# A change to a kernel

A Trainium2 kernel in Tile for eight cores. Each change is traced through the code before it is run; then its result is given, and at the end why.

## The inputs

From the reference program:

~~~python
D_MODEL = 2048
BATCH = 1
SEQ = 1024
DEPTH = 1
CHUNK = 64
EPS = 1e-6
S5_WIDTH = D_MODEL // 2
S5_GROUP = 16
S5_GROUPS = S5_WIDTH // S5_GROUP
S5_STATE = 64
S5_DT_MIN = 1e-3
S5_DT_MAX = 1e-1
RET_HEADS = 8
RET_WIDTH = D_MODEL // 2
RET_V_HEAD = RET_WIDTH // RET_HEADS
RET_QK_HEAD = RET_V_HEAD // 2
RET_QK = RET_HEADS * RET_QK_HEAD
ROPE_BASE = 10000.0
COL_SIZES = (S5_WIDTH, S5_WIDTH, RET_QK, RET_QK, RET_WIDTH, RET_WIDTH, D_MODEL, D_MODEL)
IN_COLS = 2 * S5_WIDTH + 2 * RET_QK + 2 * RET_WIDTH + 2 * D_MODEL
SPLIT_IDX = (S5_WIDTH,
             2 * S5_WIDTH,
             2 * S5_WIDTH + RET_QK,
             2 * S5_WIDTH + 2 * RET_QK,
             2 * S5_WIDTH + 2 * RET_QK + RET_WIDTH,
             2 * S5_WIDTH + 2 * RET_QK + 2 * RET_WIDTH,
             2 * S5_WIDTH + 2 * RET_QK + 2 * RET_WIDTH + D_MODEL)
kernel_name = "hybrid_s5_retention_gated_block"
_drawn_inputs = setup_float32
def setup_float32(seed: int = 0) -> dict:
    key = jax.random.key(0)
    ks = jax.random.split(key, 20)
    f32 = jnp.float32
    nrm = lambda k, s: jax.random.normal(k, s, f32)
    x = nrm(ks[0], (BATCH, SEQ, D_MODEL))
    norm_pre = 1.0 + 0.01 * nrm(ks[1], (DEPTH, D_MODEL))
    w_in = nrm(ks[2], (DEPTH, D_MODEL, IN_COLS)) * D_MODEL ** -0.5
    lam_re = -0.5 + 0.01 * nrm(ks[3], (DEPTH, S5_GROUPS, S5_STATE))
    lam_im = (math.pi * jnp.arange(S5_STATE, dtype=f32))[None, None, :] + 0.01 * nrm(ks[4], (DEPTH, S5_GROUPS, S5_STATE))
    log_step = jax.random.uniform(ks[5], (DEPTH, S5_GROUPS), f32, math.log(S5_DT_MIN), math.log(S5_DT_MAX))
    s5_b_re = nrm(ks[6], (DEPTH, S5_GROUPS, S5_STATE, S5_GROUP)) * (2 * S5_GROUP) ** -0.5
    s5_b_im = nrm(ks[7], (DEPTH, S5_GROUPS, S5_STATE, S5_GROUP)) * (2 * S5_GROUP) ** -0.5
    s5_c_re = nrm(ks[8], (DEPTH, S5_GROUPS, S5_GROUP, S5_STATE)) * (2 * S5_STATE) ** -0.5
    s5_c_im = nrm(ks[9], (DEPTH, S5_GROUPS, S5_GROUP, S5_STATE)) * (2 * S5_STATE) ** -0.5
    s5_d = nrm(ks[10], (DEPTH, S5_WIDTH))
    w_glu = nrm(ks[11], (DEPTH, S5_WIDTH, S5_WIDTH)) * S5_WIDTH ** -0.5
    b_glu = 0.01 * nrm(ks[12], (DEPTH, S5_WIDTH))
    w_proj_s5 = nrm(ks[13], (DEPTH, S5_WIDTH, D_MODEL)) * S5_WIDTH ** -0.5
    w_proj_ret = nrm(ks[14], (DEPTH, RET_WIDTH, D_MODEL)) * RET_WIDTH ** -0.5
    w_out = nrm(ks[15], (DEPTH, D_MODEL, D_MODEL)) * D_MODEL ** -0.5
    norm_post = 1.0 + 0.01 * nrm(ks[16], (DEPTH, D_MODEL))
    return {"x": x, "norm_pre": norm_pre, "w_in": w_in, "lam_re": lam_re, "lam_im": lam_im,
            "log_step": log_step, "s5_b_re": s5_b_re, "s5_b_im": s5_b_im, "s5_c_re": s5_c_re,
            "s5_c_im": s5_c_im, "s5_d": s5_d, "w_glu": w_glu, "b_glu": b_glu,
            "w_proj_s5": w_proj_s5, "w_proj_ret": w_proj_ret, "w_out": w_out, "norm_post": norm_post}
def setup_float32(seed=0):
    import zlib
    import numpy as np
    out = dict(_drawn_inputs(seed))
    spreads = {}
    factors = {'norm_pre': 10.707,
     'lam_re': 64.0,
     'lam_im': 17.397,
     'log_step': 18.164,
     's5_b_re': 34.561,
     's5_b_im': 33.483,
     's5_c_re': 34.828,
     's5_c_im': 35.524,
     'b_glu': 28.37,
     'norm_post': 46.858}
    for name, (base, spread) in spreads.items():
        noise = np.random.default_rng([zlib.crc32(name.encode()), seed]).standard_normal(out[name].shape)
        drawn = base * np.exp(spread * noise) if base else spread * noise
        out[name] = __import__('jax').numpy.asarray(drawn.astype(out[name].dtype))
    for name, factor in factors.items():
        out[name] = (out[name] * factor).astype(out[name].dtype)
    return out
def setup_inputs():
    return {k: jnp.asarray(v).astype(jnp.bfloat16) for k, v in setup_float32(0).items()}
~~~

## The kernel

This version passes the check below. Parts that the changes do not touch are left out, as marked.

~~~python
import math
import numpy as np
import ml_dtypes
import concourse.bass as bass
from concourse import mybir
from concourse.libnrt import CoreAddress, get_dma_mask_from_physical
from concourse.replica_groups import logical_to_physical_core_id
BF = mybir.dt.bfloat16
F32 = mybir.dt.float32
AF = mybir.ActivationFunctionType
OP = mybir.AluOpType
AX = mybir.AxisListType
G8 = [list(range(8))]
CORES = ("core_a", "core_b", "hbm")
EPS = 1e-6
MAGIC = 12582912.0
TWO_PI = 2.0 * math.pi
C1 = 6.28125
C2 = float(np.float32(TWO_PI - 6.28125))
C3 = float(TWO_PI - 6.28125 - C2)
INV2PI = 1.0 / TWO_PI
KV = list(range(9)) + list(range(7, -1, -1))
NK = len(KV)
def input_shard_spec():
    return {
        "lam_re": (None, CORES, None),
        "lam_im": (None, CORES, None),
        "log_step": (None, CORES),
        "s5_b_re": (None, CORES, None, None),
        "s5_b_im": (None, CORES, None, None),
        "s5_c_re": (None, CORES, None, None),
        "s5_c_im": (None, CORES, None, None),
        "s5_d": (None, CORES),
        "w_glu": (None, None, CORES),
        "b_glu": (None, CORES),
        "w_proj_s5": (None, None, CORES),
        "w_proj_ret": (None, None, CORES),
        "w_out": (None, None, CORES),
        "norm_post": (None, CORES),
    }
def _consts():
    p = np.arange(128)
    cb = np.zeros((128, 2432), np.float32)
    cb[:, 0:128] = np.eye(128)
    perm = np.zeros((128, 128))
    for base in (0, 64):
        for d in range(32):
            perm[base + d + 32, base + d] = -1.0
            perm[base + d, base + d + 32] = 1.0
    cb[:, 128:256] = perm
    cb[:, 256:384] = 1.0 / 128.0
    inv = 10000.0 ** (-np.arange(0, 64, 2, dtype=np.float64) / 64)
    ang = inv[(p % 32)][:, None] * np.arange(1024)[None, :]
    sc = np.where(p < 64, 1.0, 0.125)[:, None]
    cb[:, 384:1408] = np.cos(ang) * sc
    cb[:, 1408:2432] = np.sin(ang) * sc
    g = np.log1p(-np.exp2(-5.0 - np.arange(8)))
    i = np.arange(128)
    hb = np.zeros((8, 128, 256), np.float32)
    same = (i[:, None] // 64) == (i[None, :] // 64)
    dist = np.abs(i[:, None] - i[None, :])
    keep = same | (i[:, None] < i[None, :])
    for h in range(8):
        hb[h, :, 0:128] = np.where(keep, np.exp(dist * g[h]), 0.0)
        hb[h, :, 128:256] = np.exp((i + 1.0) * g[h])[None, :]
    hf = np.zeros((8, 128, 2), np.float32)
    for h in range(8):
        hf[h, :, 0] = np.exp((127.0 - i) * g[h])
        hf[h, :, 1] = np.exp(128.0 * g[h])
    cf = np.zeros((128, 4 + NK + 128), np.float32)
    cf[:, 0] = np.where(p < 64, math.pi / 2, 0.0)
    cf[:, 1] = np.where(p < 64, 0.0, -math.pi / 2)
    cf[:, 2] = np.where(p < 64, 1.0, -1.0)
    cf[:, 3] = EPS
    cf[:, 4:4 + NK] = np.array(KV)[None, :]
    cf[:, 4 + NK:] = np.arange(128)[None, :]
    bf = ml_dtypes.bfloat16
    return cb.astype(bf), hb.astype(bf), hf, cf
def kernel(tc, ins, outs):
    nc = tc.nc
    out = outs[0]
    cb_np, hb_np, hf_np, cf_np = _consts()
    cb_d = nc.inline_tensor(cb_np, name="cst_common")
    hb_d = nc.inline_tensor(hb_np, name="cst_head_b")
    hf_d = nc.inline_tensor(hf_np, name="cst_head_f")
    cf_d = nc.inline_tensor(cf_np, name="cst_f")
    sy, sc, ve, gp, te = nc.sync, nc.scalar, nc.vector, nc.gpsimd, nc.tensor
    with tc.sbuf_pool(name="sb", bufs=1) as sb, tc.psum_pool(name="ps", bufs=8) as pp:
        cnt = [0]
        TAGS = dict(
            w4=(5, "w_u w_qk w_v w_zs w_zr w_glu w_ps w_pr w_o0 w_o1"),
            w8=(4, "w_gs w_gr g_all0 g_all1 m_all0 m_all1"),
            hT=(4, "hT0 hT1 hT2 hT3 m_all2 m_all3 fa_c fa_d"),
            s4=(7, "bb x_my h_my hT_my ta tb argc kc ct_t st_t vv vt wv ort st trig x_res fa0 fa1 fa2 fa3"),
            s2=(8, "kth kzz kph kphr ktmp snk mt junk2 bba uT qk u2 gT zs_s zr_s qs_ k0 qx pm stb osq gsig kzt cw sw"),
            s1=(3, "c_s m0 m1 m2 m3 m4"),
            s1b=(4, "gm f0 f1 f2 f3 f4 ft jk"),
            pz=(5, "qj p_w pj_w kt zr yr ys"),
        )
        tag_of = {n: (t, b) for t, (b, ns) in TAGS.items() for n in ns.split()}
        def S(shape, dt, name):
            cnt[0] += 1
            if name in tag_of:
                t, b = tag_of[name]
                return sb.tile(shape, dt, name="%s_%d" % (name, cnt[0]), tag=t, bufs=b)
            return sb.tile(shape, dt, name=name)
        def bank(dt=F32):
            cnt[0] += 1
            return pp.tile([128, 512] if dt == F32 else [128, 1024], dt, name="b%d" % cnt[0], tag="bank")
        def after(inst, prev):
            tc.add_manual_dep(inst.ins, prev.ins.name, mybir.DependencyInfo(mybir.DependencyClass.Sync, mybir.DependencyReason.DATA), reason="load order")
            return inst
        with tc.manual_schedule(engines={mybir.EngineType.PE, mybir.EngineType.Activation, mybir.EngineType.DVE, mybir.EngineType.SP, mybir.EngineType.Pool}):
            pid = sy.partition_id()
            x_my = S([128, 2048], BF, "x_my")
            for n in range(2):
                sy.dma_start(out=x_my[:, n * 1024:(n + 1) * 1024], in_=ins["x"][0, bass.ds(pid * 128, 128), n * 1024:(n + 1) * 1024])
            warm = S([128, 2], F32, "warm")
            ve.memset(warm[:], 1.0)
            sc.activation(out=warm[:, 1:2], in_=warm[:, 0:1], func=AF.Sqrt)
            cb = S([128, 384], BF, "cb")
            sy.dma_start(out=cb[:], in_=cb_d[:, 0:384])
            ident, perm, ones = cb[:, 0:128], cb[:, 128:256], cb[:, 256:384]
            npre = S([16, 128], BF, "npre")
            sy.dma_start(out=npre[:], in_=ins["norm_pre"][0].rearrange("(k p) -> k p", p=128))
            cf = S([128, 4 + NK + 128], F32, "cf")
            sy.dma_start(out=cf[:], in_=cf_d[:])
            lamn = S([8, 4, 64], BF, "lamn")
            lsb = S([128, 8], BF, "lsb")
            sc.dma_start(out=lamn[:, 0, :], in_=ins["lam_re"][0])
            sc.dma_start(out=lamn[:, 2, :], in_=ins["lam_im"][0])
            sc.dma_start(out=lsb[:], in_=ins["log_step"][0:1, :].broadcast_to([128, 8]))
            cn = S([128, 4, 64], BF, "cn")
            sc.dma_start(out=cn[:, 0, :], in_=ins["s5_c_re"][0].rearrange("g h p -> (g h) p"))
            sc.dma_start(out=cn[:, 2, :], in_=ins["s5_c_im"][0].rearrange("g h p -> (g h) p"))
            w = ins["w_in"][0].rearrange("(k p) c -> p k c", p=128)
            w_u = S([128, 16, 128], BF, "w_u")
            w_qk = S([128, 16, 128], BF, "w_qk")
            w_v = S([128, 16, 128], BF, "w_v")
            def load_a(k0_, k1_, dep=None):
                ks = slice(k0_, k1_)
                for t, c, off, width in ((w_u, 0, 0, 128), (w_qk, 0, 2048, 64), (w_qk, 64, 2560, 64), (w_v, 0, 3072, 128)):
                    d = sy.dma_start(out=t[:, ks, c:c + width], in_=w[:, ks, bass.ds(pid * width + off, width)])
                    if dep is not None:
                        after(d, dep)
            load_a(0, 4)
            load_a(4, 8)
            bre = S([128, 8, 16], BF, "bre")
            bim = S([128, 8, 16], BF, "bim")
            for t, nm in ((bre, "s5_b_re"), (bim, "s5_b_im")):
                for hf_ in (0, 64):
                    sy.dma_start(out=t[hf_:hf_ + 64], in_=ins[nm][0].rearrange("g p h -> p g h"))
            def wcols(name, off, width, dep=None):
                t = S([128, 16, width], BF, name)
                d = sy.dma_start(out=t[:], in_=w[:, :, bass.ds(pid * width + off, width)])
                if dep is not None:
                    after(d, dep)
                return t
            eps = cf[:, 3:4]
            junk2 = S([128, 1024], BF, "junk2")
            junk = S([128, 1024], BF, "junk2")
            ssq = S([128, 4], F32, "ssq")
            for n in range(2):
                c0 = n * 1024
                sc.activation(out=junk[:, n * 512:(n + 1) * 512], in_=x_my[:, c0:c0 + 512], func=AF.Square, accum_out=ssq[:, n:n + 1])
                ve.scalar_tensor_tensor(out=junk2[:, n * 512:(n + 1) * 512], in0=x_my[:, c0 + 512:c0 + 1024], scalar=1.0, in1=x_my[:, c0 + 512:c0 + 1024],
                                        op0=OP.mult, op1=OP.mult, accum_out=ssq[:, 2 + n:3 + n])
            npT = bank(BF)
            te.transpose(out=npT[:, 0:16], in_=npre[:], identity=ident[0:16, 0:16])
            rst = S([128, 3], F32, "rst")
            ve.tensor_reduce(out=rst[:, 0:1], in_=ssq[:], axis=AX.X, op=OP.add)
            gpre = S([128, 16], F32, "gpre")
            ve.tensor_copy(out=gpre[:], in_=npT[:, 0:16])
            sc.activation(out=rst[:, 1:2], in_=rst[:, 0:1], func=AF.Sqrt, bias=eps, scale=1.0 / 2048)
            ve.reciprocal(out=rst[:, 2:3], in_=rst[:, 1:2])
            h_my = S([128, 2048], BF, "h_my")
# ... lines 177 to 182 left out
            PIECES = ((0, 2), (2, 4), (4, 8), (8, 12), (12, 16))
            NP = len(PIECES)
            def scale_h(eng, c0, c1):
                if eng is sc:
                    sc.activation(out=h_my[:, c0:c1], in_=x_my[:, c0:c1], func=AF.Copy, scale=rst[:, 2:3])
                else:
                    ve.tensor_scalar(out=h_my[:, c0:c1], in0=x_my[:, c0:c1], scalar1=rst[:, 2:3], scalar2=None, op0=OP.mult)
            scale_h(ve, 0, 512)
            scale_h(sc, 1024, 1536)
            scale_h(ve, 512, 1024)
            scale_h(sc, 1536, 2048)
            cc_cm = tc.collective(replica_groups=G8, shared_outs=[t[:] for t in hTq + g_all + yr_all + ys_all], sems=NP + 7)
            cc = cc_cm.__enter__()
            evac = []
            tb_ = []
            for (k0_, k1_) in PIECES:
                nk = k1_ - k0_
                pb = bank(BF)
                for k in range(k0_, k1_):
                    te.transpose(out=pb[:, (k - k0_) * 128:(k - k0_ + 1) * 128], in_=h_my[:, k * 128:(k + 1) * 128], identity=ident)
# ... lines 203 to 206 left out
                for k in range(k0_, k1_):
                    inc += cc.remote_dma_broadcast_einops(
                        hk(k).rearrange("p (r t) -> p r t", r=8), hT_my[:, k, :],
                        remote_sem=cc.sems[len(evac) - 1], repeat="R p f -> S p R f",
                        local_sem=cc.sems[NP + 6])
                tb_.append(inc)
            for i, (k0_, k1_) in enumerate(PIECES):
                cc.wait_inc(cc.sems[i], tb_[i], acquire=[hTq[k0_ // 4][:, k0_ % 4:(k0_ % 4) + k1_ - k0_, :]])
            load_a(8, 12, evac[4])
            load_a(12, 16, evac[4])
            def gather(slot, dst, src):
                i = cc.remote_dma_broadcast_einops(dst, src, remote_sem=cc.sems[NP + slot], repeat="R p f -> S p R f")
                cc.wait_inc(cc.sems[NP + slot], i, acquire=[dst])
            w_zs = wcols("w_zs", 1024, 128, evac[4])
            dsk = S([16, 128], BF, "dsk")
# ... lines 222 to 224 left out
            hb = S([128, 256], BF, "hb")
            hf = S([128, 2], F32, "hf")
            sy.dma_start(out=hb[:], in_=hb_d[bass.ds(pid, 1)].rearrange("o p c -> (o p) c"))
            sy.dma_start(out=hf[:], in_=hf_d[bass.ds(pid, 1)].rearrange("o p c -> (o p) c"))
            dmask, xi = hb[:, 0:128], hb[:, 128:256]
            zeta, g128 = hf[:, 0:1], hf[:, 1:2]
            trig = S([128, 2048], BF, "trig")
            sy.dma_start(out=trig[:], in_=cb_d[:, 384:2432])
            cos_t, sin_t = trig[:, 0:1024], trig[:, 1024:2048]
            w_zr = wcols("w_zr", 4096, 128)
            w_gs = wcols("w_gs", 5120, 256)
            w_gr = wcols("w_gr", 7168, 256)
            kt = S([128, 8, 128], BF, "kt")
            gp.memset(kt[:], 0.0)
            ub = [bank(), bank()]
            qb = [bank(), bank()]
            vb = [bank(), bank()]
            def group_a(k):
                for j in range(8):
                    te.matmul(ub[j // 4][:, (j % 4) * 128:(j % 4 + 1) * 128],
                              lhsT=hk(k).rearrange("p (c j) -> p c j", j=8)[:, :, j], rhs=w_u[:, k, :],
                              start=(k == 0 and j % 4 == 0), stop=(k == 15), skip_group_check=True)
                for n in range(2):
                    te.matmul(qb[n][:], lhsT=w_qk[:, k, :], rhs=hk(k)[:, n * 512:(n + 1) * 512], start=(k == 0), stop=(k == 15))
                for t in range(8):
                    te.matmul(vb[t // 4][:, (t % 4) * 128:(t % 4 + 1) * 128],
                              lhsT=hk(k)[:, t * 128:(t + 1) * 128], rhs=w_v[:, k, :],
                              start=(k == 0 and t % 4 == 0), stop=(k == 15), skip_group_check=True)
            ve.tensor_copy(out=lamn[:].rearrange("g (a b) p -> g a b p", b=2)[:, :, 1, :], in_=lamn[:].rearrange("g (a b) p -> g a b p", b=2)[:, :, 0, :])
            ve.tensor_copy(out=cn[:].rearrange("g (a b) p -> g a b p", b=2)[:, :, 1, :], in_=cn[:].rearrange("g (a b) p -> g a b p", b=2)[:, :, 0, :])
            lamT = bank(BF)
            te.transpose(out=lamT[:, 0:8], in_=lamn[:, 0:2, :].rearrange("g i p -> g (i p)"), identity=ident[0:8, 0:8])
            te.transpose(out=lamT[:, 8:16], in_=lamn[:, 2:4, :].rearrange("g i p -> g (i p)"), identity=ident[0:8, 0:8])
            cT = bank(BF)
            te.transpose(out=cT[:, 0:128], in_=cn[:, 0:2, :].rearrange("g i p -> g (i p)"), identity=ident)
            te.transpose(out=cT[:, 128:256], in_=cn[:, 2:4, :].rearrange("g i p -> g (i p)"), identity=ident)
            for k in range(16):
                group_a(k)
            c_s = S([128, 2, 8, 16], F32, "c_s")
            ve.tensor_scalar(out=c_s[:].rearrange("p a g h -> p (a g h)"), in0=cT[:, 0:256], scalar1=cf[:, 2:3], scalar2=None, op0=OP.mult)
            lam = S([128, 16], F32, "lam")
            ve.tensor_copy(out=lam[:], in_=lamT[:, 0:16])
            lr, li = lam[:, 0:8], lam[:, 8:16]
            sm = S([128, 24, 8], F32, "sm")
            smn = [0]
            def small():
                smn[0] += 1
                return sm[:, smn[0] - 1, :]
# ... lines 273 to 276 left out
            ve.tensor_tensor(out=ang, in0=li, in1=step, op=OP.mult)
            def reduce_angle(dst, src, tmp, terms, eng=ve):
                eng.tensor_scalar(out=tmp, in0=src, scalar1=INV2PI, scalar2=MAGIC, op0=OP.mult, op1=OP.add)
                ve.tensor_scalar(out=tmp, in0=tmp, scalar1=-MAGIC, scalar2=None, op0=OP.add)
                cur = src
                for c in terms:
                    ve.scalar_tensor_tensor(out=dst, in0=tmp, scalar=-c, in1=cur, op0=OP.mult, op1=OP.add)
                    cur = dst
                ve.tensor_scalar(out=dst, in0=dst, scalar1=3.1415925, scalar2=-3.1415925, op0=OP.min, op1=OP.max)
# ... lines 286 to 289 left out
            reduce_angle(th8, t8s, small(), (C1, C2))
            argc = S([128, 1024], F32, "argc")
            kc = S([128, 1024], F32, "kc")
            ct_t = S([128, 8, 128], F32, "ct_t")
            st_t = S([128, 8, 128], F32, "st_t")
            gp.tensor_tensor(out=argc[:].rearrange("p (g c) -> p g c", g=8), in0=th8.unsqueeze(2).broadcast_to([128, 8, 128]),
                             in1=cf[:, 4 + NK:].unsqueeze(1).broadcast_to([128, 8, 128]), op=OP.mult)
            gp.tensor_scalar(out=kc[:], in0=argc[:], scalar1=INV2PI, scalar2=MAGIC, op0=OP.mult, op1=OP.add)
            gp.tensor_scalar(out=kc[:], in0=kc[:], scalar1=-MAGIC, scalar2=-TWO_PI, op0=OP.add, op1=OP.mult)
            gp.tensor_tensor(out=argc[:], in0=argc[:], in1=kc[:], op=OP.add)
            f3 = lambda t: t[:].rearrange("p g c -> p (g c)")
            kv = cf[:, 4:4 + NK]
            kvb = kv.unsqueeze(1).broadcast_to([128, 8, NK])
# ... lines 303 to 317 left out
            sn, sh, s2 = small(), small(), small()
            sc.activation(out=sn, in_=th, func=AF.Sin)
            sc.activation(out=sh, in_=th, func=AF.Sin, scale=0.5)
            snk = S([128, 2, 8, NK], F32, "snk")
            sc.activation(out=snk[:], in_=kphr[:], func=AF.Sin)
            r8 = mag[:, :, 8]
            sc.activation(out=f3(st_t), in_=argc[:], func=AF.Sin, scale=1.0 - 1e-5)
            sc.activation(out=kc[:], in_=argc[:], func=AF.Sin, scale=0.5)
            e_t = S([128, 2, 8, NK], F32, "e_t")
            ve.tensor_tensor(out=e_t[:], in0=snk[:], in1=mag[:].unsqueeze(1).broadcast_to([128, 2, 8, NK]), op=OP.mult)
            E1, E2 = e_t[:, 0], e_t[:, 1]
            em, om = small(), small()
            ve.tensor_scalar(out=om, in0=tn, scalar1=-1.0, scalar2=1.0, op0=OP.mult, op1=OP.add)
            ve.reciprocal(out=om, in_=om)
            ve.scalar_tensor_tensor(out=em, in0=tn, scalar=2.0, in1=om, op0=OP.mult, op1=OP.mult)
# ... lines 333 to 365 left out
            ve.tensor_copy(out=bbs[64:128], in_=bbi[64:128])
            def outer(dst, a0, e0, a1, e1, ks, nk, op):
                ta = S([128, 8, nk, 16], F32, "ta")
                tb = S([128, 8, nk, 16], F32, "tb")
                sh4 = [128, 8, nk, 16]
                ve.tensor_tensor(out=ta[:], in0=a0.unsqueeze(2).broadcast_to(sh4), in1=e0[:, :, ks:ks + nk].unsqueeze(3).broadcast_to(sh4), op=OP.mult)
                gp.tensor_tensor(out=tb[:], in0=a1.unsqueeze(2).broadcast_to(sh4), in1=e1[:, :, ks:ks + nk].unsqueeze(3).broadcast_to(sh4), op=OP.mult)
                f4 = lambda t: t[:].rearrange("p g k h -> p (g k h)")
                if op == "sub":
                    ve.tensor_tensor(out=f4(dst), in0=f4(ta), in1=f4(tb), op=OP.subtract)
                else:
                    ve.scalar_tensor_tensor(out=f4(dst), in0=f4(ta), scalar=-1.0, in1=f4(tb), op0=OP.mult, op1=OP.subtract)
            bba = S([128, 8, 8, 16], BF, "bba")
            outer(bba, bbr, E1, bbi, E2, 9, 8, "sub")
            ve.tensor_tensor(out=kc[:], in0=kc[:], in1=kc[:], op=OP.mult)
            ve.tensor_scalar(out=f3(ct_t), in0=kc[:], scalar1=-2.0, scalar2=1.0, op0=OP.mult, op1=OP.add)
            cab = S([128, 8, 9, 16], BF, "cab")
            outer(cab, c_s[:, 0], E1, c_s[:, 1], E2, 0, 9, "sub")
            qj = S([128, 8, 8, 16], BF, "qj")
            outer(qj, c_s[:, 0], E2, c_s[:, 1], E1, 1, 8, "negadd")
            def evac_a():
                uT = S([128, 8, 8, 16], BF, "uT")
                for n in range(2):
                    sc.copy(out=uT[:, :, n * 4:(n + 1) * 4, :].rearrange("p g j h -> p j g h"),
                            in_=ub[n][:].rearrange("p (j g h) -> p j g h", j=4, g=8))
                qk = S([128, 1024], BF, "qk")
                v_sb = S([128, 8, 128], BF, "v_sb")
                for n in range(2):
                    ve.tensor_copy(out=qk[:, n * 512:(n + 1) * 512], in_=qb[n][:])
                    sc.copy(out=v_sb[:, n * 4:(n + 1) * 4, :].rearrange("p t e -> p (t e)"), in_=vb[n][:])
                return uT, qk, v_sb
            uT, qk, v_sb = evac_a()
            def proj_unit(wt, c0, n):
                b = bank()
                for k in range(16):
                    te.matmul(b[:], lhsT=wt[:, k, c0:c0 + 128], rhs=hk(k)[:, n * 512:(n + 1) * 512], start=(k == 0), stop=(k == 15))
                return b
# ... lines 403 to 405 left out
            zrg = S([128, 1024], BF, "zr_s")
            def silu_unit(wt, t, sg_, n):
                b = proj_unit(wt, 0, n)
                r = slice(n * 512, (n + 1) * 512)
                sc.activation(out=sg_[:, r], in_=b[:], func=AF.Sigmoid)
                ve.tensor_tensor(out=t[:, r], in0=b[:], in1=sg_[:, r], op=OP.mult)
            sg = S([128, 2, 2, 1024], BF, "sg")
            def gate_unit(M, a, n):
                b = proj_unit((w_gs, w_gr)[a], M * 128, n)
                sc.activation(out=sg[:, M, a, n * 512:(n + 1) * 512], in_=b[:], func=AF.Sigmoid)
# ... lines 416 to 530 left out
            for n in range(2):
                ob = bank()
                for t4 in range(4):
# ... lines 534 to 536 left out
                    if t:
                        te.matmul(o, lhsT=stb[:, t, :], rhs=qx[:, t, :], start=False, stop=True, skip_group_check=True)
                obs.append(ob)
            gb = bank(BF)
            gate_b = proj_unit(w_gs, 0, 0)
            for t in range(8):
                te.transpose(out=gb[:, t * 128:(t + 1) * 128], in_=gT[:, t].rearrange("p g h -> p (g h)"), identity=ident)
            cc.wait_inc(cc.sems[NP + 6], 16 * gp.remote_dma_broadcast_local_sem_inc, acquire_for_writing=[hT_my[:]], block_collective=True)
            g_my = S([128, 1024], BF, "g_my")
            for n in range(2):
                ve.tensor_copy(out=g_my[:, n * 512:(n + 1) * 512].rearrange("p (c t) -> p t c", t=8),
                               in_=gb[:].rearrange("p (t c) -> p t c", t=8)[:, :, n * 64:(n + 1) * 64])
                gather(n, g_all[n][:], g_my[:, n * 512:(n + 1) * 512])
            for n in range(2):
                sc.activation(out=osq[:, n * 512:(n + 1) * 512], in_=obs[n][:], func=AF.Square)
# ... lines 552 to 564 left out
            w_glu = S([128, 8, 128], BF, "w_glu")
            sy.dma_start(out=w_glu[:], in_=ins["w_glu"][0].rearrange("(k p) c -> p k c", p=128))
            w_ps = S([128, 8, 256], BF, "w_ps")
            sy.dma_start(out=w_ps[:], in_=ins["w_proj_s5"][0].rearrange("(k p) c -> p k c", p=128))
            w_pr = S([128, 8, 256], BF, "w_pr")
            sy.dma_start(out=w_pr[:], in_=ins["w_proj_ret"][0].rearrange("(k p) c -> p k c", p=128))
            x_res = S([128, 8, 256], BF, "x_res")
            sy.dma_start(out=x_res[:], in_=ins["x"][0].rearrange("(t p) c -> p t c", p=128)[:, :, bass.ds(pid * 256, 256)])
            gpost = S([128, 256], BF, "gpost")
            sy.dma_start(out=gpost[:], in_=ins["norm_post"][0:1, :].broadcast_to([128, 256]))
            w_o = []
            for i in range(2):
                w_o.append(S([128, 8, 256], BF, "w_o%d" % i))
                sy.dma_start(out=w_o[i][:], in_=ins["w_out"][0].rearrange("(k p) c -> p k c", p=128)[:, i * 8:(i + 1) * 8, :])
            gate_unit(1, 0, 0)
            gate_unit(0, 1, 0)
# ... lines 581 to 592 left out
            BLK = ((0, 256), (256, 256), (512, 256), (768, 128), (896, 128))
            NB = len(BLK)
            ssa = [S([128, 8, n_ // 128], F32, "ssa%d" % b) for b, (_, n_) in enumerate(BLK)]
            def open_back(m_, f_, blks):
                nt = sum(BLK[b][1] for b in blks) // 128
                cm = tc.collective(replica_groups=G8, shared_outs=[t[:] for t in m_ + f_] + [ssa[b][:] for b in blks], sems=3 * len(blks))
                c = cm.__enter__()
                sems = iter(c.sems)
                return cm, c, sems
            def route(src_logical, dst_logical, node):
                sp = logical_to_physical_core_id(src_logical, node)
                dp = logical_to_physical_core_id(dst_logical, node)
                ca = CoreAddress.from_physical(dp)
                return ca.pnc, ca.rid, get_dma_mask_from_physical(sp, dp)
            def to_root(pairs):
                s_ = next(cc_s)
                for arm in tc.SwitchCoreId([mybir.EngineType.Pool], n=128):
                    r = arm.logical % 8
                    root = arm.logical - r
                    pnc, rid, mask = route(arm.logical, root, arm.node_id_4)
                    for dst, src in pairs:
                        cc.remote_dma(dst[:, r, :], src, remote_sem=s_, pid=pnc, routing_id=rid, dma_engine_mask=mask)
                    if r == 0:
                        total = sum(bin(route(root + q, root, arm.node_id_4)[2]).count("1") for q in range(8))
                        cc.wait_inc(s_, total * len(pairs), acquire=[d for d, _ in pairs])
            def gather2(dst, src, acq):
                s_ = next(cc_s)
                i = cc.remote_dma_broadcast_einops(dst, src, remote_sem=s_, repeat="R p f -> S p R f")
                cc.wait_inc(s_, i, acquire=[acq])
            def proj(b):
                t0_, TB = BLK[b]
                h_, q0 = t0_ // 512, t0_ % 512
                m = S([128, 2, TB], BF, "m%d" % b)
                for M in range(2):
                    mb = bank()
                    for a, (wt, y) in enumerate(((w_pr, yr_all), (w_ps, ys_all))):
                        for k in range(8):
                            te.matmul(mb[:, a * TB:(a + 1) * TB], lhsT=wt[:, k, M * 128:(M + 1) * 128], rhs=y[h_][:, k, q0:q0 + TB],
                                      start=(k == 0 and a == 0), stop=(k == 7), skip_group_check=True)
                    gm = S([128, 2, TB], BF, "gm")
                    for a in range(2):
                        ve.tensor_tensor(out=gm[:, a], in0=mb[:, a * TB:(a + 1) * TB], in1=sg[:, M, 1 - a, t0_:t0_ + TB], op=OP.mult)
                    ve.tensor_tensor(out=m[:, M, :], in0=gm[:, 0], in1=gm[:, 1], op=OP.add)
                gather2(m_all[b].rearrange("p r m t -> p r (m t)"), m[:].rearrange("p m t -> p (m t)"), m_all[b])
            def final(b):
                t0_, TB = BLK[b]
                NT = TB // 128
                ob = bank()
                ss = S([128, NT], F32, "ss%d" % b)
                for t in range(NT):
                    for k in range(16):
                        te.matmul(ob[:, t * 256:(t + 1) * 256], lhsT=m_all[b][:, k // 2, k % 2, t * 128:(t + 1) * 128], rhs=w_o[k // 8][:, k % 8, :],
                                  start=(k == 0 and t == 0), stop=(k == 15), skip_group_check=True)
                    jk = S([128, 256], BF, "jk")
                    sc.activation(out=jk[:], in_=ob[:, t * 256:(t + 1) * 256], func=AF.Square, accum_out=ss[:, t:t + 1])
                gather2(ssa[b][:], ss[:], ssa[b][:])
                return ob
            def finish(b, ob):
                t0_, TB = BLK[b]
                NT = TB // 128
                rs = S([128, 3, NT], F32, "rs%d" % b)
                ve.tensor_reduce(out=rs[:, 0, :], in_=ssa[b][:].rearrange("p r t -> p t r"), axis=AX.X, op=OP.add)
                sc.activation(out=rs[:, 1, :], in_=rs[:, 0, :], func=AF.Sqrt, bias=eps, scale=1.0 / 2048)
                ve.reciprocal(out=rs[:, 2, :], in_=rs[:, 1, :])
                pairs = []
                for t in range(NT):
                    tt = t0_ // 128 + t
                    f = S([128, 256], BF, "f%d" % b)
                    ft = S([128, 256], F32, "ft")
                    ve.scalar_tensor_tensor(out=ft[:], in0=ob[:, t * 256:(t + 1) * 256], scalar=rs[:, 2, t:t + 1], in1=gpost[:], op0=OP.mult, op1=OP.mult)
                    ve.tensor_tensor(out=f[:], in0=ft[:], in1=x_res[:, tt, :], op=OP.add)
                    pairs.append((fa[tt], f[:]))
                to_root(pairs)
                for t in range(NT):
                    tt = t0_ // 128 + t
                    sy.dma_start(out=out[0, tt * 128:(tt + 1) * 128, :].rearrange("p (r c) -> p r c", r=8), in_=fa[tt])
            m01 = [S([128, 8, 2, 256], BF, "m_all%d" % b) for b in range(2)]
            f01 = [S([128, 8, 256], BF, "fa%d" % b) for b in range(4)]
            for t in f01:
                gp.memset(t[:], 0.0)
            cc_cm, cc, cc_s = open_back(m01, f01, (0, 1))
            m_all = [t[:] for t in m01]
            fa = [t[:] for t in f01]
            proj(0)
            proj(1)
# ... lines 678 to 684 left out
            gate_unit(1, 1, 1)
            cc_cm.__exit__(None, None, None)
            m2 = S([128, 8, 2, 256], BF, "m_all2")
            m3 = S([128, 2, 8, 2, 128], BF, "m_all3")
            f2 = [S([128, 2, 8, 256], BF, "fa_%s" % i) for i in "cd"]
            for t in f2:
                ve.memset(t[:], 0.0)
            cc_cm, cc, cc_s = open_back([m2, m3], f2, (2, 3, 4))
            m_all += [m2[:], m3[:, 0], m3[:, 1]]
            fa += [f2[i // 2][:, i % 2] for i in range(4)]
            proj(2)
            proj(3)
            proj(4)
            o2 = final(2)
# ... lines 699 to 705 left out
~~~

## The check

Each version is built for the chip and then run in the instruction-level simulator with its race detector on. The run must end, and the outputs must be finite and agree with the reference within bounds. A version can fail by a data race, a semaphore race, a deadlock, NaN or inf, wrong values, a read of memory that it has not written, or a refusal by the build. The simulator fills memory that was never written with NaN and refuses most reads of bytes that still belong to an earlier tile. Tile gives a tile its slot at its first write; tiles of one tag take their slots in the order in which the code first writes them, while other ready work may be reordered; a deadlock over slots is found when the kernel is built.

## Change 1, to the kernel above

~~~diff
--- before.py
+++ after.py
@@ -23,6 +23,7 @@
 NK = len(KV)
 def input_shard_spec():
     return {
+        "x": (None, CORES, None),
         "lam_re": (None, CORES, None),
         "lam_im": (None, CORES, None),
         "log_step": (None, CORES),
@@ -75,15 +76,16 @@
     cf[:, 4:4 + NK] = np.array(KV)[None, :]
     cf[:, 4 + NK:] = np.arange(128)[None, :]
     bf = ml_dtypes.bfloat16
-    return cb.astype(bf), hb.astype(bf), hf, cf
+    cbf = np.concatenate([cb[:, 0:384].astype(bf), cf.view(bf)], axis=1)
+    return cbf, cb[:, 384:].astype(bf), hb.astype(bf), hf
 def kernel(tc, ins, outs):
     nc = tc.nc
     out = outs[0]
-    cb_np, hb_np, hf_np, cf_np = _consts()
+    cb_np, tr_np, hb_np, hf_np = _consts()
     cb_d = nc.inline_tensor(cb_np, name="cst_common")
     hb_d = nc.inline_tensor(hb_np, name="cst_head_b")
     hf_d = nc.inline_tensor(hf_np, name="cst_head_f")
-    cf_d = nc.inline_tensor(cf_np, name="cst_f")
+    tr_d = nc.inline_tensor(tr_np, name="cst_trig")
     sy, sc, ve, gp, te = nc.sync, nc.scalar, nc.vector, nc.gpsimd, nc.tensor
     with tc.sbuf_pool(name="sb", bufs=1) as sb, tc.psum_pool(name="ps", bufs=8) as pp:
         cnt = [0]
@@ -93,7 +95,7 @@
             hT=(4, "hT0 hT1 hT2 hT3 m_all2 m_all3 fa_c fa_d"),
             s4=(7, "bb x_my h_my hT_my ta tb argc kc ct_t st_t vv vt wv ort st trig x_res fa0 fa1 fa2 fa3"),
             s2=(8, "kth kzz kph kphr ktmp snk mt junk2 bba uT qk u2 gT zs_s zr_s qs_ k0 qx pm stb osq gsig kzt cw sw"),
-            s1=(3, "c_s m0 m1 m2 m3 m4"),
+            s1=(3, "wm c_s m0 m1 m2 m3 m4"),
             s1b=(4, "gm f0 f1 f2 f3 f4 ft jk"),
             pz=(5, "qj p_w pj_w kt zr yr ys"),
         )
@@ -110,29 +112,23 @@
         def after(inst, prev):
             tc.add_manual_dep(inst.ins, prev.ins.name, mybir.DependencyInfo(mybir.DependencyClass.Sync, mybir.DependencyReason.DATA), reason="load order")
             return inst
+        x_my = S([128, 2048], BF, "x_my")
+        for n in range(2):
+            sy.dma_start(out=x_my[:, n * 1024:(n + 1) * 1024], in_=ins["x"][0, :, n * 1024:(n + 1) * 1024])
+        warm = S([128, 2], F32, "warm")
+        ve.memset(warm[:], 1.0)
+        sc.activation(out=warm[:, 1:2], in_=warm[:, 0:1], func=AF.Sqrt)
+        wm = S([128, 512], BF, "wm")
+        gp.memset(wm[:], 0.0)
+        NCF = 4 + NK + 128
+        cb = S([128, 384 + 2 * NCF], BF, "cb")
+        sy.dma_start(out=cb[:], in_=cb_d[:])
+        ident, perm, ones = cb[:, 0:128], cb[:, 128:256], cb[:, 256:384]
+        cf = cb[:, 384:384 + 2 * NCF].bitcast(F32)
+        npre = S([16, 128], BF, "npre")
+        sy.dma_start(out=npre[:], in_=ins["norm_pre"][0].rearrange("(k p) -> k p", p=128))
         with tc.manual_schedule(engines={mybir.EngineType.PE, mybir.EngineType.Activation, mybir.EngineType.DVE, mybir.EngineType.SP, mybir.EngineType.Pool}):
             pid = sy.partition_id()
-            x_my = S([128, 2048], BF, "x_my")
-            for n in range(2):
-                sy.dma_start(out=x_my[:, n * 1024:(n + 1) * 1024], in_=ins["x"][0, bass.ds(pid * 128, 128), n * 1024:(n + 1) * 1024])
-            warm = S([128, 2], F32, "warm")
-            ve.memset(warm[:], 1.0)
-            sc.activation(out=warm[:, 1:2], in_=warm[:, 0:1], func=AF.Sqrt)
-            cb = S([128, 384], BF, "cb")
-            sy.dma_start(out=cb[:], in_=cb_d[:, 0:384])
-            ident, perm, ones = cb[:, 0:128], cb[:, 128:256], cb[:, 256:384]
-            npre = S([16, 128], BF, "npre")
-            sy.dma_start(out=npre[:], in_=ins["norm_pre"][0].rearrange("(k p) -> k p", p=128))
-            cf = S([128, 4 + NK + 128], F32, "cf")
-            sy.dma_start(out=cf[:], in_=cf_d[:])
-            lamn = S([8, 4, 64], BF, "lamn")
-            lsb = S([128, 8], BF, "lsb")
-            sc.dma_start(out=lamn[:, 0, :], in_=ins["lam_re"][0])
-            sc.dma_start(out=lamn[:, 2, :], in_=ins["lam_im"][0])
-            sc.dma_start(out=lsb[:], in_=ins["log_step"][0:1, :].broadcast_to([128, 8]))
-            cn = S([128, 4, 64], BF, "cn")
-            sc.dma_start(out=cn[:, 0, :], in_=ins["s5_c_re"][0].rearrange("g h p -> (g h) p"))
-            sc.dma_start(out=cn[:, 2, :], in_=ins["s5_c_im"][0].rearrange("g h p -> (g h) p"))
             w = ins["w_in"][0].rearrange("(k p) c -> p k c", p=128)
             w_u = S([128, 16, 128], BF, "w_u")
             w_qk = S([128, 16, 128], BF, "w_qk")
@@ -143,19 +139,27 @@
                     d = sy.dma_start(out=t[:, ks, c:c + width], in_=w[:, ks, bass.ds(pid * width + off, width)])
                     if dep is not None:
                         after(d, dep)
+            def wcols(name, off, width, dep=None):
+                t = S([128, 16, width], BF, name)
+                d = sy.dma_start(out=t[:], in_=w[:, :, bass.ds(pid * width + off, width)])
+                if dep is not None:
+                    after(d, dep)
+                return t
             load_a(0, 4)
+            lamn = S([8, 4, 64], BF, "lamn")
+            lsb = S([128, 8], BF, "lsb")
+            sy.dma_start(out=lamn[:, 0, :], in_=ins["lam_re"][0])
+            sy.dma_start(out=lamn[:, 2, :], in_=ins["lam_im"][0])
+            sy.dma_start(out=lsb[:], in_=ins["log_step"][0:1, :].broadcast_to([128, 8]))
+            cn = S([128, 4, 64], BF, "cn")
+            sy.dma_start(out=cn[:, 0, :], in_=ins["s5_c_re"][0].rearrange("g h p -> (g h) p"))
+            sy.dma_start(out=cn[:, 2, :], in_=ins["s5_c_im"][0].rearrange("g h p -> (g h) p"))
             load_a(4, 8)
             bre = S([128, 8, 16], BF, "bre")
             bim = S([128, 8, 16], BF, "bim")
             for t, nm in ((bre, "s5_b_re"), (bim, "s5_b_im")):
                 for hf_ in (0, 64):
                     sy.dma_start(out=t[hf_:hf_ + 64], in_=ins[nm][0].rearrange("g p h -> p g h"))
-            def wcols(name, off, width, dep=None):
-                t = S([128, 16, width], BF, name)
-                d = sy.dma_start(out=t[:], in_=w[:, :, bass.ds(pid * width + off, width)])
-                if dep is not None:
-                    after(d, dep)
-                return t
             eps = cf[:, 3:4]
             junk2 = S([128, 1024], BF, "junk2")
             junk = S([128, 1024], BF, "junk2")
@@ -165,6 +169,11 @@
                 sc.activation(out=junk[:, n * 512:(n + 1) * 512], in_=x_my[:, c0:c0 + 512], func=AF.Square, accum_out=ssq[:, n:n + 1])
                 ve.scalar_tensor_tensor(out=junk2[:, n * 512:(n + 1) * 512], in0=x_my[:, c0 + 512:c0 + 1024], scalar=1.0, in1=x_my[:, c0 + 512:c0 + 1024],
                                         op0=OP.mult, op1=OP.mult, accum_out=ssq[:, 2 + n:3 + n])
+            wb = bank()
+            def warm_pe(n):
+                for _ in range(n):
+                    te.matmul(wb[:], lhsT=wm[:, 0:128], rhs=wm[:], start=True, stop=True)
+            warm_pe(8)
             npT = bank(BF)
             te.transpose(out=npT[:, 0:16], in_=npre[:], identity=ident[0:16, 0:16])
             rst = S([128, 3], F32, "rst")
@@ -191,7 +200,8 @@
             scale_h(sc, 1024, 1536)
             scale_h(ve, 512, 1024)
             scale_h(sc, 1536, 2048)
-            cc_cm = tc.collective(replica_groups=G8, shared_outs=[t[:] for t in hTq + g_all + yr_all + ys_all], sems=NP + 7)
+            x_res = S([128, 8, 256], BF, "x_res")
+            cc_cm = tc.collective(replica_groups=G8, shared_outs=[t[:] for t in hTq + g_all + yr_all + ys_all] + [x_res[:]], sems=NP + 8)
             cc = cc_cm.__enter__()
             evac = []
             tb_ = []
@@ -210,6 +220,8 @@
                         remote_sem=cc.sems[len(evac) - 1], repeat="R p f -> S p R f",
                         local_sem=cc.sems[NP + 6])
                 tb_.append(inc)
+            i = cc.remote_dma_broadcast_einops(x_res[:], x_my[:].rearrange("p (s f) -> p s f", s=8), remote_sem=cc.sems[NP + 7], rearrange="R P S F -> S P R F")
+            cc.wait_inc(cc.sems[NP + 7], i, acquire=[x_res[:]])
             for i, (k0_, k1_) in enumerate(PIECES):
                 cc.wait_inc(cc.sems[i], tb_[i], acquire=[hTq[k0_ // 4][:, k0_ % 4:(k0_ % 4) + k1_ - k0_, :]])
             load_a(8, 12, evac[4])
@@ -229,7 +241,7 @@
             dmask, xi = hb[:, 0:128], hb[:, 128:256]
             zeta, g128 = hf[:, 0:1], hf[:, 1:2]
             trig = S([128, 2048], BF, "trig")
-            sy.dma_start(out=trig[:], in_=cb_d[:, 384:2432])
+            sy.dma_start(out=trig[:], in_=tr_d[:])
             cos_t, sin_t = trig[:, 0:1024], trig[:, 1024:2048]
             w_zr = wcols("w_zr", 4096, 128)
             w_gs = wcols("w_gs", 5120, 256)
@@ -258,6 +270,7 @@
             cT = bank(BF)
             te.transpose(out=cT[:, 0:128], in_=cn[:, 0:2, :].rearrange("g i p -> g (i p)"), identity=ident)
             te.transpose(out=cT[:, 128:256], in_=cn[:, 2:4, :].rearrange("g i p -> g (i p)"), identity=ident)
+            warm_pe(3)
             for k in range(16):
                 group_a(k)
             c_s = S([128, 2, 8, 16], F32, "c_s")
@@ -290,8 +303,8 @@
             reduce_angle(th8, t8s, small(), (C1, C2))
             argc = S([128, 1024], F32, "argc")
             kc = S([128, 1024], F32, "kc")
-            ct_t = S([128, 8, 128], F32, "ct_t")
-            st_t = S([128, 8, 128], F32, "st_t")
+            ct_t = kc[:].rearrange("p (g c) -> p g c", g=8)
+            st_t = argc[:].rearrange("p (g c) -> p g c", g=8)
             gp.tensor_tensor(out=argc[:].rearrange("p (g c) -> p g c", g=8), in0=th8.unsqueeze(2).broadcast_to([128, 8, 128]),
                              in1=cf[:, 4 + NK:].unsqueeze(1).broadcast_to([128, 8, 128]), op=OP.mult)
             gp.tensor_scalar(out=kc[:], in0=argc[:], scalar1=INV2PI, scalar2=MAGIC, op0=OP.mult, op1=OP.add)
@@ -321,8 +334,8 @@
             snk = S([128, 2, 8, NK], F32, "snk")
             sc.activation(out=snk[:], in_=kphr[:], func=AF.Sin)
             r8 = mag[:, :, 8]
-            sc.activation(out=f3(st_t), in_=argc[:], func=AF.Sin, scale=1.0 - 1e-5)
             sc.activation(out=kc[:], in_=argc[:], func=AF.Sin, scale=0.5)
+            sc.activation(out=argc[:], in_=argc[:], func=AF.Sin, scale=1.0 - 1e-5)
             e_t = S([128, 2, 8, NK], F32, "e_t")
             ve.tensor_tensor(out=e_t[:], in0=snk[:], in1=mag[:].unsqueeze(1).broadcast_to([128, 2, 8, NK]), op=OP.mult)
             E1, E2 = e_t[:, 0], e_t[:, 1]
@@ -375,10 +388,11 @@
                     ve.tensor_tensor(out=f4(dst), in0=f4(ta), in1=f4(tb), op=OP.subtract)
                 else:
                     ve.scalar_tensor_tensor(out=f4(dst), in0=f4(ta), scalar=-1.0, in1=f4(tb), op0=OP.mult, op1=OP.subtract)
+            cc.wait_inc(cc.sems[NP + 6], 16 * gp.remote_dma_broadcast_local_sem_inc, acquire_for_writing=[hT_my[:]], block_collective=True)
             bba = S([128, 8, 8, 16], BF, "bba")
             outer(bba, bbr, E1, bbi, E2, 9, 8, "sub")
             ve.tensor_tensor(out=kc[:], in0=kc[:], in1=kc[:], op=OP.mult)
-            ve.tensor_scalar(out=f3(ct_t), in0=kc[:], scalar1=-2.0, scalar2=1.0, op0=OP.mult, op1=OP.add)
+            ve.tensor_scalar(out=kc[:], in0=kc[:], scalar1=-2.0, scalar2=1.0, op0=OP.mult, op1=OP.add)
             cab = S([128, 8, 9, 16], BF, "cab")
             outer(cab, c_s[:, 0], E1, c_s[:, 1], E2, 0, 9, "sub")
             qj = S([128, 8, 8, 16], BF, "qj")
@@ -541,7 +555,6 @@
             gate_b = proj_unit(w_gs, 0, 0)
             for t in range(8):
                 te.transpose(out=gb[:, t * 128:(t + 1) * 128], in_=gT[:, t].rearrange("p g h -> p (g h)"), identity=ident)
-            cc.wait_inc(cc.sems[NP + 6], 16 * gp.remote_dma_broadcast_local_sem_inc, acquire_for_writing=[hT_my[:]], block_collective=True)
             g_my = S([128, 1024], BF, "g_my")
             for n in range(2):
                 ve.tensor_copy(out=g_my[:, n * 512:(n + 1) * 512].rearrange("p (c t) -> p t c", t=8),
@@ -568,8 +581,6 @@
             sy.dma_start(out=w_ps[:], in_=ins["w_proj_s5"][0].rearrange("(k p) c -> p k c", p=128))
             w_pr = S([128, 8, 256], BF, "w_pr")
             sy.dma_start(out=w_pr[:], in_=ins["w_proj_ret"][0].rearrange("(k p) c -> p k c", p=128))
-            x_res = S([128, 8, 256], BF, "x_res")
-            sy.dma_start(out=x_res[:], in_=ins["x"][0].rearrange("(t p) c -> p t c", p=128)[:, :, bass.ds(pid * 256, 256)])
             gpost = S([128, 256], BF, "gpost")
             sy.dma_start(out=gpost[:], in_=ins["norm_post"][0:1, :].broadcast_to([128, 256]))
             w_o = []
@@ -604,9 +615,9 @@
                 dp = logical_to_physical_core_id(dst_logical, node)
                 ca = CoreAddress.from_physical(dp)
                 return ca.pnc, ca.rid, get_dma_mask_from_physical(sp, dp)
-            def to_root(pairs):
+            def to_root(pairs, t0_):
                 s_ = next(cc_s)
-                for arm in tc.SwitchCoreId([mybir.EngineType.Pool], n=128):
+                for arm in tc.SwitchCoreId([mybir.EngineType.Pool, mybir.EngineType.SP], n=128):
                     r = arm.logical % 8
                     root = arm.logical - r
                     pnc, rid, mask = route(arm.logical, root, arm.node_id_4)
@@ -615,6 +626,8 @@
                     if r == 0:
                         total = sum(bin(route(root + q, root, arm.node_id_4)[2]).count("1") for q in range(8))
                         cc.wait_inc(s_, total * len(pairs), acquire=[d for d, _ in pairs])
+                        for tt, (dst, _) in enumerate(pairs):
+                            sy.dma_start(out=out[0, t0_ + tt * 128:t0_ + (tt + 1) * 128, :].rearrange("p (r c) -> p r c", r=8), in_=dst)
             def gather2(dst, src, acq):
                 s_ = next(cc_s)
                 i = cc.remote_dma_broadcast_einops(dst, src, remote_sem=s_, repeat="R p f -> S p R f")
@@ -637,16 +650,16 @@
             def final(b):
                 t0_, TB = BLK[b]
                 NT = TB // 128
-                ob = bank()
+                obs_ = [bank() for _ in range(NT)]
                 ss = S([128, NT], F32, "ss%d" % b)
                 for t in range(NT):
                     for k in range(16):
-                        te.matmul(ob[:, t * 256:(t + 1) * 256], lhsT=m_all[b][:, k // 2, k % 2, t * 128:(t + 1) * 128], rhs=w_o[k // 8][:, k % 8, :],
-                                  start=(k == 0 and t == 0), stop=(k == 15), skip_group_check=True)
+                        te.matmul(obs_[t][:, 0:256], lhsT=m_all[b][:, k // 2, k % 2, t * 128:(t + 1) * 128], rhs=w_o[k // 8][:, k % 8, :],
+                                  start=(k == 0), stop=(k == 15))
                     jk = S([128, 256], BF, "jk")
-                    sc.activation(out=jk[:], in_=ob[:, t * 256:(t + 1) * 256], func=AF.Square, accum_out=ss[:, t:t + 1])
+                    sc.activation(out=jk[:], in_=obs_[t][:, 0:256], func=AF.Square, accum_out=ss[:, t:t + 1])
                 gather2(ssa[b][:], ss[:], ssa[b][:])
-                return ob
+                return obs_
             def finish(b, ob):
                 t0_, TB = BLK[b]
                 NT = TB // 128
@@ -659,17 +672,12 @@
                     tt = t0_ // 128 + t
                     f = S([128, 256], BF, "f%d" % b)
                     ft = S([128, 256], F32, "ft")
-                    ve.scalar_tensor_tensor(out=ft[:], in0=ob[:, t * 256:(t + 1) * 256], scalar=rs[:, 2, t:t + 1], in1=gpost[:], op0=OP.mult, op1=OP.mult)
+                    ve.scalar_tensor_tensor(out=ft[:], in0=ob[t][:, 0:256], scalar=rs[:, 2, t:t + 1], in1=gpost[:], op0=OP.mult, op1=OP.mult)
                     ve.tensor_tensor(out=f[:], in0=ft[:], in1=x_res[:, tt, :], op=OP.add)
                     pairs.append((fa[tt], f[:]))
-                to_root(pairs)
-                for t in range(NT):
-                    tt = t0_ // 128 + t
-                    sy.dma_start(out=out[0, tt * 128:(tt + 1) * 128, :].rearrange("p (r c) -> p r c", r=8), in_=fa[tt])
+                to_root(pairs, t0_)
             m01 = [S([128, 8, 2, 256], BF, "m_all%d" % b) for b in range(2)]
             f01 = [S([128, 8, 256], BF, "fa%d" % b) for b in range(4)]
-            for t in f01:
-                gp.memset(t[:], 0.0)
             cc_cm, cc, cc_s = open_back(m01, f01, (0, 1))
             m_all = [t[:] for t in m01]
             fa = [t[:] for t in f01]
@@ -687,11 +695,10 @@
             m2 = S([128, 8, 2, 256], BF, "m_all2")
             m3 = S([128, 2, 8, 2, 128], BF, "m_all3")
             f2 = [S([128, 2, 8, 256], BF, "fa_%s" % i) for i in "cd"]
-            for t in f2:
-                ve.memset(t[:], 0.0)
             cc_cm, cc, cc_s = open_back([m2, m3], f2, (2, 3, 4))
             m_all += [m2[:], m3[:, 0], m3[:, 1]]
             fa += [f2[i // 2][:, i % 2] for i in range(4)]
+            sc.activation(out=warm[:, 1:2], in_=warm[:, 0:1], func=AF.Sqrt)
             proj(2)
             proj(3)
             proj(4)
~~~

### Trace

1. The diff in order.
 - `input_shard_spec`: `x` is split on dim 1, 128 rows per core.
 - `_consts`, inline tensors: `cf` is packed behind 384 columns of `cb`; the trig table becomes `tr_d`.
 - `TAGS`: `wm` joins `s1` (3 slots).
 - First loads: moved ahead of `manual_schedule`; `lamn`, `lsb` and `cn` loads move to SP.
 - `wb`, `warm_pe(8)`, `warm_pe(3)`: one more PSUM bank and dummy matmuls.
 - `x_res`: now a shared output filled by a broadcast from `x_my` on `sems[NP + 7]`; its later load goes.
 - `ct_t`, `st_t`: become views of `kc`, `argc`; the Sin order swaps.
 - The wait on `sems[NP + 6]` moves before `outer(bba…)`.
 - `to_root`: SP joins the switch and the output store moves into the root arm; fa memsets go.
 - `final`/`finish`: one bank per 128 tokens. One extra Sqrt on `warm`.

2. Sharded `x`. The local shape is [1, 128, 2048], so `ins["x"][0, :, n * 1024:(n + 1) * 1024]` is [128, 1024]. The only other printed read, the `x_res` load over all 1024 rows, is removed. Shard order must match `pid`; `w_u` columns at `pid * 128` already meet `lam_re` sharded with the same `CORES`.

3. Packed constants. `NK` is 17, so `NCF` = 4 + 17 + 128 = 149 floats, or 298 bf16 columns. `cbf` is [128, 682] and the tile is `384 + 2 * NCF` = 682 wide. The view starts at byte 768, a multiple of 4, as the Trainium skill's SBUF page on operand start alignment requires. Column 3 is still eps, 4 to 20 the powers, 21 to 148 the ramp. `cb[:, 384:]` has 2432 − 384 = 2048 columns, matching `trig`. Every byte comes from the one `cb` DMA.

4. Warm-up matmuls. `wm` is fully set by `gp.memset(wm[:], 0.0)` before PE reads it; GpSimd writes SBUF here. `lhsT` is [128, 128], `rhs` [128, 512], output 512 fp32, exactly one 2 KiB bank, `start=True` each time. No other engine touches `wb`.

5. Can bank slots deadlock at the front? First writes run `wb`, `npT`, five `pb`: seven. `lamT` takes the eighth; `cT` can take `npT`'s, read early into `gpre`. The last `wb` access is `warm_pe(3)`, ahead of `group_a(0)` on PE. The six banks `ub`, `qb`, `vb` then need six frees: `wb` and the five `pb`. With `lamT` and `cT` that is 8 of 8, and none of those frees waits on `group_a`. The count fits exactly.

6. Tag `s1`. `wm` is 1024 bytes, `c_s` 256 fp32 = 1024, `m0` 2·256·2 = 1024. Writes: `wm` slot 0, `c_s` 1, `m0` 2, `m1` after `wm`, `m2` after `c_s`, `m3` after `m0`, `m4` after `m1`. `wm` ends at `warm_pe(3)`, long before `m1`, so no cycle forms.

7. The `x_res` exchange. The source view is p, s, f = 128, 8, 256; pattern `"R P S F -> S P R F"` gives core S, at [p, r, f], core r's row p, column S·256 + f. The removed load put row t·128 + p, column pid·256 + f at [p, t, f]; with t = r these agree. The semaphore list has `NP + 8` entries, so `NP + 7` is the last index and belongs to this exchange only. Each core issues all its hT sends and this send before its first wait, so no core waits for a send queued behind its own wait. `acquire=[x_res[:]]` comes before the reads in `finish`.

8. Tag `s4`, 7 slots. The printed first users are `x_my`, `h_my`, `x_res`, `hT_my`, `trig`, `argc`, `kc`: full. Later `bb`, `ta`, `tb` need `x_my`, `h_my`, `hT_my`. `x_res` stays to the end, but `ct_t` and `st_t` no longer take slots. With `x_res`, `trig`, `argc`, `kc` held, three remain for exactly `bb`, `ta`, `tb`.

9. Could `hT_my`'s slot then wait on something later? Its send completion is taken by `cc.wait_inc(cc.sems[NP + 6], 16 * …)`. With the old position, after all the `outer` calls, a third tile would have needed that slot first; the new position precedes `outer(bba…)`, whose `ta`, `tb` are printed. Sixteen broadcasts, 2 + 2 + 4 + 4 + 4, carry that local semaphore; the `x_res` send does not, so the count stands. The first write of `bb` is in left-out lines.

10. Does anything hold `x_my` until its send has read it? The new send names no `local_sem`, and its receive wait covers only incoming data. The comparison is `f%d`: its `cc.remote_dma` also names no local semaphore, and tag `s1b` has 4 slots. In the last collective the `f2` and `ft` tiles share them, so `f3` may take a sent tile's slot with no exit between. The source read of such a send is thus likely tracked as an ordinary access there, and the same tracking holds `x_my` for its next owner. This is a different send call, so some doubt stays.

11. In-place trig. `kc` is written from `argc` at scale 0.5 first, then `argc` from itself at full scale; both are ScalarE in that order. Reversed, the half angle would be lost; it is not. Then `kc` is squared and turned into 1 − 2·kc², the cosine. `f3` uses are replaced, and both views are [128, 8, 128] like the tiles they replace. Their later reads are left out.

12. Output stores. For r == 0 the Pool wait acquires each `dst`, then SP stores rows `t0_ + tt * 128`. For block 2: 512 and 640; block 3: 768; block 4: 896. This equals the old `tt * 128`. The DMA and the wait share an arm, so Tile has a dependency from Pool to SP through `dst`. Other cores neither fill nor read `fa`, which removes the need for the zeros; `r` = 0 to 7 at the root fill all of [128, 8, 256]. Slots for `fa` can be given by the collective, as `m_all` gets its own without a memset.

13. `final`. Each t uses its own bank with `start=(k == 0)`, clearing only that bank's bits, and ScalarE reads t = 0 while PE fills another bank. Blocks 0 and 1 hold four banks, blocks 2 to 4 hold 2 + 1 + 1, leaving four for `proj` and gates. `finish` reads `ob[t][:, 0:256]` for the same NT. The Sqrt on `warm` reads column 0, set by the memset; the tile is untagged and never reused.

14. Forecast: a pass. The riskiest new access is the send out of `x_my` from a slot soon reused; dependency tracking of the send's source closes it. The next doubts are SP inside `SwitchCoreId` and unseen `s4` users. No printed line leads to a failure.

Verdict before the run: it passes the check (chance of passing: 72 in 100).

### Result

The version passed the check.

## Why change 1 passed

A near version deadlocked:

~~~text
concourse.bass_interp.DeadlockException: Deadlock detected!
Tile tb_74_650 (needed by I-652, InstTensorTensor from kernel.py::385) is waiting for a slot of tag 's4' of pool 'sb' (bufs=7); all of that tag's slots are held by argc_60_587, bb_70_638, hT_my_22_166, kc_61_588, ta_73_649, trig_44_252, x_res_33_181.
If the tiles on a line above must be live at the same time, raise bufs= for their tag or give some of them another tag.
Core 0, ins I-653, InstTensorTensor from kernel.py::388 deadlocked waiting for instruction I-652, InstTensorTensor from kernel.py::385 to complete in instruction I-653
[cut]
~~~

From that version to this one:

~~~diff
--- before.py
+++ after.py
@@ -389,4 +389,5 @@
                 else:
                     ve.scalar_tensor_tensor(out=f4(dst), in0=f4(ta), scalar=-1.0, in1=f4(tb), op0=OP.mult, op1=OP.subtract)
+            cc.wait_inc(cc.sems[NP + 6], 16 * gp.remote_dma_broadcast_local_sem_inc, acquire_for_writing=[hT_my[:]], block_collective=True)
             bba = S([128, 8, 8, 16], BF, "bba")
             outer(bba, bbr, E1, bbi, E2, 9, 8, "sub")
@@ -555,5 +556,4 @@
             for t in range(8):
                 te.transpose(out=gb[:, t * 128:(t + 1) * 128], in_=gT[:, t].rearrange("p g h -> p (g h)"), identity=ident)
-            cc.wait_inc(cc.sems[NP + 6], 16 * gp.remote_dma_broadcast_local_sem_inc, acquire_for_writing=[hT_my[:]], block_collective=True)
             g_my = S([128, 1024], BF, "g_my")
             for n in range(2):
~~~

The place most likely to break is tag `s4` with 7 slots when `outer(bba, ...)` writes `tb`. The change fills `x_res` early and makes `st_t` a view of `argc` and `ct_t` a view of `kc`. So `x_res`, `trig`, `argc` and `kc` stay live, leaving three slots for `bb`, `ta` and `tb`; two come from `x_my` and `h_my`, and the third can only be that of `hT_my`.

`hT_my` is the source of 16 sends counted on `cc.sems[NP + 6]`. Only `acquire_for_writing=[hT_my[:]]` tells Tile which count frees those bytes for a new writer. This version makes that call before `outer`.

The near version makes it after the `gT` transposes, later than the first write of `tb`. Its message lists exactly seven holders: `argc`, `bb`, `hT_my`, `kc`, `ta`, `trig`, `x_res`, with `tb_74_650` waiting. The only difference is the position of that call.

In the kernel before the change the late position was harmless: `argc` was last read by its two Sin activations, likely giving `tb` a slot, and `x_res` was loaded later. The rule comes from the message and the code: a slot passes on only after its tile's last announced use. A chip run is not run.

The trace in hindsight. The forecast was right. Steps 8 and 9 decided it: three slots for `bb`, `ta`, `tb`, with `hT_my`'s released by the moved call; the near run confirms both.

Step 12 is false in "For r == 0 the Pool wait acquires each `dst`": `cc.wait_inc` there has no `block_collective=True`, so it executes nothing on Pool. The SP store, a later read of `dst` in that arm, waits for the arm's count itself.

Step 10 infers tracking of `x_my`'s send from `f3` reusing a slot, which depends on the left-out order of `finish`; the pass settles that nothing was reported, not the mechanism. Step 12's slots without memset was a guess that the build accepted. SP inside `SwitchCoreId` and the unseen `s4` users are settled by the pass.

To carry over. When a change makes tiles of a shared tag live longer or start earlier, count the live tiles at each new first write, and check that any source of sends with a `local_sem` whose slot is needed has its completion declared before that write in program order.
